# A change to a kernel

A Trainium2 kernel in Tile. Each change is traced through the code before it is run; then its result is given, and at the end why.

## The inputs

From the reference program:

~~~python
D_MODEL = 1024
BATCH = 1
SEQ = 256
DEPTH = 2
DEC_BATCH = 8
DEC_SEQ = 4
PAST_LEN = 1024
PAGE_SIZE = 128
N_META = 16
HEAD_DIM = 64
N_Q_HEADS = 8
N_KV_HEADS = 2
Q_PER_KV = N_Q_HEADS // N_KV_HEADS
ATTN_WIDTH = N_Q_HEADS * HEAD_DIM
KV_WIDTH = N_KV_HEADS * HEAD_DIM
WINDOW = 128
ATTN_BLOCK = 128
ROPE_THETA = 10000.0
D_RNN = D_MODEL
N_LRU_BLOCKS = 8
LRU_BLOCK = D_RNN // N_LRU_BLOCKS
CONV_W = 4
LRU_C = 8.0
D_FF = -(-8 * D_MODEL // (3 * 256)) * 256
LN_EPS = 1e-5
NEG_INF = -1e30
DEEPNORM_ALPHA = (2 * DEPTH) ** 0.25
DEEPNORM_BETA = (8 * DEPTH) ** -0.25
Q_END = ATTN_WIDTH
K_END = Q_END + KV_WIDTH
V_END = K_END + KV_WIDTH
XR_END = V_END + D_RNN
GATE_END = XR_END + D_RNN
GA_END = GATE_END + D_MODEL
D_IN = GA_END + D_MODEL
kernel_name = 'griffin_swa_sink_rglru_deepnorm_meta_step'
~~~

The reference program's inputs, by name, type and shape:

~~~text
x_prompt: float32 [1, 256, 1024]
x_sample: float32 [8, 4, 1024]
cache_win_k: float32 [2, 8, 128, 2, 64]
cache_win_v: float32 [2, 8, 128, 2, 64]
state_conv: float32 [2, 8, 3, 1024]
state_lru: float32 [2, 8, 1024]
meta_tokens: float32 [16, 1024]
w_in: float32 [2, 1024, 4864]
w_attn_proj: float32 [2, 512, 1024]
w_lru_proj: float32 [2, 1024, 1024]
w_out: float32 [2, 1024, 1024]
attn_sinks: float32 [2, 8]
conv_w: float32 [2, 4, 1024]
conv_b: float32 [2, 1024]
lru_wa: float32 [2, 8, 128, 128]
lru_ba: float32 [2, 1024]
lru_wx: float32 [2, 8, 128, 128]
lru_bx: float32 [2, 1024]
lru_lambda: float32 [2, 1024]
ln1_g: float32 [2, 1024]
ln1_b: float32 [2, 1024]
w_ffn_in: float32 [2, 1024, 5632]
w_ffn_out: float32 [2, 2816, 1024]
ln2_g: float32 [2, 1024]
ln2_b: float32 [2, 1024]
~~~

## The kernel

This version passes the check below.

~~~python
import functools
import itertools
import math
from contextlib import ExitStack
import concourse.bass as bass
import concourse.tile as tile
from concourse import mybir
F32 = mybir.dt.float32
F32R = mybir.dt.float32r
BF = mybir.dt.bfloat16
AF = mybir.ActivationFunctionType
OP = mybir.AluOpType
AX = mybir.AxisListType
D = 1024
T = 304
NMETA = 16
SEQ = 256
NP = NMETA + SEQ
NB = 8
NS = 4
WIN = 128
DFF = 2816
DEPTH = 2
ALPHA = (2 * DEPTH) ** 0.25
EPS = 1e-5
EXT = 3 + NP + 7 * NB
CW = EXT - 3
SAMP0 = NP + 3
NVEC = 12
CW0, CB, BA, BX, LAM, G1, B1, G2, B2 = 0, 4, 5, 6, 7, 8, 9, 10, 11
BIG = -8e30
PLAN = (
    dict(a0=10, ad=2, c0=14, cd=1, g0=18, gd=0.75, r=23.5, p0=29.5, pd=1, m0=33.5, sx=21.5, vt=8),
    dict(a0=12, ad=3.5, c0=13.5, cd=1.5, g0=16.5, gd=1.25, r=26, p0=26, pd=2.25, m0=30, sx=9, vt=8),
)
LRU_AT = {("ga", 3): 0, ("ga", 5): 1, ("ga", 7): 2, ("gate", 1): 3}
GROUP = (("k", 0), ("v", 0), ("q", 0), ("q", 1))
NWARM = 8
NC = 2
HOOK = 4
BEHIND = ((0, 3, 4, 5), (0, 4, 7, 9))
FINISH = ((), (), (), range(8), (), ())
PIECES = (0, 1, 2)
LO_POOL = frozenset()
ON_POOL = {("conv", 1), ("fo", 1), ("gb", 0), ("gg", 0), ("gg", 1), ("gh", 0), ("gh", 1), ("gh4", 0), ("radd", 1), ("sq", 1), ("sum", 0), ("sum", 1), ("x0", 0)}
TAIL = (0, 2, 3, 5, 4, 1, 6, 7)
POOL_OFF = (1, 3, 4, 6, 7)
POOL_MUL = (3, 4, 6, 7)
DVE_AFF = (1, 2, 4, 5, 7)
RAW, WB, SLOTS = 3, 5, 51
FPARTS = ((0, 8), (8, 14), (14, 22))
LAG = 1
NGA = (2, 2)
def ffn_order():
    order, due = [], {min(b + LAG, 22): (a, b) for a, b in FPARTS}
    for f in range(2, 23):
        if f in due:
            order.append(due[f])
        if f < 22:
            order.append(f)
    return order
def unit_list():
    units = []
    for l in range(DEPTH):
        def w_in(col):
            return [("w_in", l, k, col) for k in range(8)]
        for p in range(4):
            units.append(("m", [("w_in", l, k, c) for k in (2 * p, 2 * p + 1) for c in GROUP]))
        for t in (2, 3):
            units.append(("m", w_in(("q", t))))
        for t in range(NGA[l]):
            units.append(("m", w_in(("ga", t))))
        for t in range(8):
            units.append(("m", w_in(("xr", t))))
        for c in ("ga", "gate", "gl"):
            for t in range(NGA[l] if c == "ga" else 0, 8):
                units.append(("m", w_in((c, t))))
                j = LRU_AT.get((c, t))
                if j is not None:
                    units.append(("l", [("lru", l, 2 * j + i, w) for i in range(2) for w in range(2)]))
        for t in range(0, 8, 2):
            units.append(("m", [("ap", l, k, t + i) for i in range(2) for k in range(4)]))
        for t in range(8):
            units.append(("m", [("rp", l, k, t) for k in range(8)]))
        for t in range(8):
            units.append(("m", [("out", l, k, t) for k in range(8)]))
        for p in range(4):
            units.append(("m", [("fi", l, k, h * 22 + f) for k in (2 * p, 2 * p + 1) for f in (0, 1) for h in (0, 1)]))
        for f in ffn_order():
            if isinstance(f, tuple):
                units += [("m", [("fo", l, k, t) for k in range(*f)]) for t in range(8)]
            else:
                units += [("m", [("fi", l, k, h * 22 + f) for k in range(8)]) for h in range(2)]
    return units
def chunk_list(units):
    chunks, u = [], 0
    while u < len(units):
        c, n = [], 0
        while u < len(units) and n + len(units[u][1]) <= 16:
            n += len(units[u][1])
            c.append(u)
            u += 1
        chunks.append(c)
    return chunks
UNITS = unit_list()
CHUNKS = chunk_list(UNITS)
def trunk_kernel(ctx, tc, I, O):
    nc = tc.nc
    dve, act, pe, pool, sp = nc.vector, nc.scalar, nc.tensor, nc.gpsimd, nc.sync
    consts = ctx.enter_context(tc.tile_pool(name="consts", bufs=1))
    wpool = ctx.enter_context(tc.tile_pool(name="wpool", bufs=1))
    slots = ctx.enter_context(tc.tile_pool(name="slots", bufs=1))
    small = ctx.enter_context(tc.tile_pool(name="small", bufs=1))
    psum = ctx.enter_context(tc.tile_pool(name="psum", bufs=1, space=bass.MemoryType.PSUM))
    LA = WB - 1
    def slot(name, shape, dt=F32):
        n = 1
        for s in shape[1:]:
            n *= s
        assert n <= 2 * EXT, (name, shape)
        t = slots.tile([128, 2 * EXT], dt, name=name, tag="s", bufs=SLOTS)
        v = t[:, :n]
        if len(shape) == 3:
            v = v.rearrange("p (a b) -> p a b", a=shape[1])
        elif len(shape) == 4:
            v = v.rearrange("p (a b c) -> p a b c", a=shape[1], b=shape[2])
        return v
    def bank(name="ps"):
        return psum.tile([128, 512], F32, name=name, tag="p", bufs=8)
    def tiny(tag, n, dt=F32, bufs=4):
        return small.tile([128, n], dt, name=nm(tag), tag=tag, bufs=bufs)
    def on(key, l):
        return pool if (key, l) in ON_POOL else dve
    uid = [0]
    def nm(s):
        uid[0] += 1
        return f"{s}_{uid[0]}"
    offs, o = [], 0
    for c in CHUNKS:
        offs.append(o)
        o += 128 * 128 * sum(len(UNITS[u][1]) for u in c)
    chunk_of = {u: i for i, c in enumerate(CHUNKS) for u in c}
    raw, parts = {}, {}
    state = {"chunk": 0, "unit": 0}
    def load_chunk():
        i = state["chunk"]
        if i >= len(CHUNKS):
            return
        state["chunk"] += 1
        n = 128 * sum(len(UNITS[u][1]) for u in CHUNKS[i])
        t = wpool.tile([128, 2048], F32, name=f"raw{i}", tag="raw", bufs=RAW)
        src = bass.AP(tensor=I["wts"].tensor, offset=I["wts"].offset + offs[i], ap=[[n, 128], [1, n]])
        if i == 0:
            for a, b in ((0, 512), (512, 1024), (1024, n)):
                sp.dma_start(t[:, a:b], src[:, a:b])
                if a == 0:
                    for h in range(2):
                        sp.dma_start(xt[0][:, h], I["xT"][0][:, h])
                elif a == 512:
                    sp.dma_start(xt[1], I["xT"][1])
        elif i == 1:
            for a, b in ((0, 1024), (1024, n)):
                sp.dma_start(t[:, a:b], src[:, a:b])
        else:
            sp.dma_start(t[:, :n], src)
        raw[i] = t
    def prep(between=()):
        u = state["unit"]
        state["unit"] += 1
        kind, tiles = UNITS[u]
        i = chunk_of[u]
        o = 128 * sum(len(UNITS[x][1]) for x in CHUNKS[i] if x < u)
        n = 128 * len(tiles)
        if kind == "l":
            hi = slot(nm("lwh"), [128, n], F32R)
            lo = slot(nm("lwl"), [128, n], F32R)
        else:
            hi = wpool.tile([128, 1024], F32R, name=nm("wh"), tag="wh", bufs=WB)
            lo = wpool.tile([128, 1024], F32R, name=nm("wl"), tag="wl", bufs=WB)
        pieces = 2 if u in PIECES else 1
        for p in range(pieces):
            s = slice(p * n // pieces, (p + 1) * n // pieces)
            r = raw[i][:, o + s.start:o + s.stop]
            act.activation(hi[:, s], r, AF.Copy)
            (pool if u in LO_POOL else dve).tensor_sub(lo[:, s], r, hi[:, s].bitcast(F32))
            for f in between[p:p + 1]:
                f()
        parts[u] = (hi, lo)
        if u == CHUNKS[i][-1]:
            del raw[i]
            load_chunk()
    main_units = [u for u, x in enumerate(UNITS) if x[0] == "m"]
    order = {u: j for j, u in enumerate(main_units)}
    def ahead(u):
        j = min(order[u] + LA, len(main_units) - 1)
        while state["unit"] <= main_units[j]:
            prep()
    warm = slot("warm", [128, 512], BF)
    dve.memset(warm, 0.0)
    wps = bank("warmps")
    for _ in range(NWARM):
        pe.matmul(wps, warm[:, :128], warm, start=True, stop=True)
    xt = []
    for j in range(4):
        t = slot(f"xt{j}", [128, 2, T])
        xt.append(t)
    load_chunk()
    sp.dma_start(xt[2], I["xT"][2])
    load_chunk()
    sp.dma_start(xt[3], I["xT"][3])
    def const(name, shape, dt=F32, eng=None):
        t = consts.tile(shape, dt, name=name)
        (eng or sp).dma_start(t, I[name])
        return t
    load_chunk()
    identf = const("identf", [128, 128])
    identb = const("identb", [128, 128], BF)
    cvec = const("cvec", [128, DEPTH, NVEC, 8])
    sinks = const("sinks", [128, DEPTH, 9])
    mask1 = const("mask1", [128, 144], BF)
    mask2 = const("mask2", [128, 256], BF)
    mask0 = const("mask0", [16, 16], BF)
    masks = const("masks", [128, 2, 160], BF)
    stc = const("stc", [128, DEPTH, 8, NB, 3])
    sth = const("sth", [128, DEPTH, 8, NB])
    cache = {}
    def load_cache(l):
        for n, w in (("kc", WIN + NS), ("vc", 128)):
            for j in range(2):
                cache[n, j] = slot(nm(n), [128, 4, w])
        for j in range(2):
            sp.dma_start(cache["kc", j][:, :, :WIN], I["kcache"][l][:, 4 * j:4 * j + 4])
            sp.dma_start(cache["vc", j], I["vcache"][l][:, 4 * j:4 * j + 4])
    def load_rope():
        t = slot(nm("rope"), [128, 2, T])
        sp.dma_start(t, I["rope"])
        return t[:, 0, :], t[:, 1, :]
    ones = consts.tile([128, 128], F32, name="ones")
    dve.memset(ones, 1.0 / D)
    onesm = consts.tile([128, 128], F32, name="onesm")
    dve.memset(onesm, -1.0 / D)
    onesc = consts.tile([128, 128], F32, name="onesc")
    dve.memset(onesc, 1.0 / (128 * NC))
    eps = consts.tile([128, 1], F32, name="eps")
    dve.memset(eps, EPS)
    qblk = consts.tile([128, NB, 2, 4, NS], F32, name="qblk")
    dve.memset(qblk, 0.0)
    def vec(l, v, i):
        return cvec[:, l, v, i:i + 1]
    nsink = consts.tile([128, DEPTH, 9], F32, name="nsink")
    hb = consts.tile([128, DEPTH, 2, 8], F32, name="hb")
    sps = consts.tile([128, DEPTH, 8], F32, name="sps")
    ag = consts.tile([128, DEPTH, 4, 8], F32, name="ag")
    bch = consts.tile([128, DEPTH, 2, 8, 2], F32R, name="bch")
    bcl = consts.tile([128, DEPTH, 2, 8, 2], F32R, name="bcl")
    def derive():
        pool.tensor_scalar(nsink, sinks, -1.0, None, op0=OP.mult)
        pool.tensor_scalar(hb, cvec[:, :, BA:BX + 1, :], 0.5, None, op0=OP.mult)
        pool.tensor_scalar(ag, cvec[:, :, G1:B2 + 1, :], ALPHA, None, op0=OP.mult)
        for i, v in enumerate((B1, B2)):
            for j, w in enumerate((v, v - 1)):
                pool.tensor_copy(bch[:, :, i, :, j], cvec[:, :, w, :])
                pool.tensor_sub(bcl[:, :, i, :, j], cvec[:, :, w, :], bch[:, :, i, :, j].bitcast(F32))
        lam = cvec[:, :, LAM, :]
        w = consts.tile([128, 6, DEPTH, 8], F32, name="spw")
        e, z, z2, p, mx, sp_ = (w[:, i] for i in range(6))
        act.activation(e, lam, AF.Abs)
        act.activation(e, e, AF.Exp, scale=-1.0)
        pool.tensor_scalar(z, e, 2.0, None, op0=OP.add)
        dve.reciprocal(z, z)
        pool.tensor_mul(z, z, e)
        pool.tensor_mul(z2, z, z)
        pool.memset(p, 1.0 / 19)
        for n in range(17, 0, -2):
            pool.tensor_mul(p, p, z2)
            pool.tensor_scalar(p, p, 1.0 / n, None, op0=OP.add)
        pool.tensor_mul(p, p, z)
        pool.tensor_scalar(mx, lam, -1.0, 0.0, op0=OP.mult, op1=OP.max)
        pool.tensor_scalar(p, p, 2.0, None, op0=OP.mult)
        pool.tensor_add(sp_, p, mx)
        pool.tensor_scalar(sps, sp_, 2.0, None, op0=OP.mult)
    class Split:
        def __init__(self, name, width):
            self.name, self.width, self.pairs = name, width, {}
        def pair(self, j):
            if j not in self.pairs:
                self.pairs[j] = tuple(slot(nm(self.name + c), [128, 2, self.width], F32R) for c in "hl")
            return self.pairs[j]
        def at(self, k, cs):
            h, lo = self.pair(k // 2)
            return h[:, k % 2, cs], lo[:, k % 2, cs]
    class State:
        pass
    def split(parts, x, scale=None):
        h, lo = parts
        if scale is None:
            act.activation(h, x, AF.Copy)
            dve.tensor_sub(lo, x, h.bitcast(F32))
        else:
            act.activation(h, x, AF.Copy, scale=scale)
            dve.scalar_tensor_tensor(lo, x, scale, h.bitcast(F32), op0=OP.mult, op1=OP.subtract)
    def product(ps, n, u, i0, ks, xs, cs, start=True, stop=True):
        hi, lo = parts[u]
        for i, k in enumerate(ks):
            w = slice((i0 + i) * 128, (i0 + i + 1) * 128)
            xh, xl = xs.at(k, cs)
            first, last = start and i == 0, stop and i == len(ks) - 1
            pe.matmul(ps[:, :n], hi[:, w], xh, start=first, stop=False)
            pe.matmul(ps[:, :n], lo[:, w], xh, start=False, stop=False)
            pe.matmul(ps[:, :n], hi[:, w], xl, start=False, stop=last)
    X = []
    xs = Split("x", T)
    with tc.manual_schedule(engines={mybir.EngineType.Activation, mybir.EngineType.DVE}):
        def split_x(t):
            split(xs.at(t, slice(0, T)), xt[t // 2][:, t % 2, :])
        prep((lambda: split_x(0), lambda: split_x(1)))
        for t in range(2, 8):
            if t % 2 == 0:
                prep()
            split_x(t)
    def first_x():
        for j in range(4):
            x = slot(nm("X"), [128, 2, T])
            on("x0", 0).tensor_scalar(x, xt[j], ALPHA, None, op0=OP.mult)
            X.append(x)
        derive()
    un = iter(main_units)
    def job(name, n, src, cs, ks=range(8), fills=()):
        u = next(un)
        ahead(u)
        ps = bank(nm(name))
        ks, h = list(ks), (len(ks) + 1) // 2
        product(ps, n, u, 0, ks[:h], src, cs, stop=False)
        for f, a in fills:
            f(*a)
        product(ps, n, u, h, ks[h:], src, cs, start=False)
        return ps
    def grouped(name, cols, src, between=None):
        bs = [bank(nm(name)) for _ in cols]
        for p in range(4):
            u = next(un)
            ahead(u)
            hi, lo = parts[u]
            for i in range(2):
                k = 2 * p + i
                if k == HOOK and between is not None:
                    between()
                w = [slice((4 * i + c) * 128, (4 * i + c + 1) * 128) for c in range(4)]
                for c, (ccs, n) in enumerate(cols):
                    xh, xl = src.at(k, ccs)
                    pe.matmul(bs[c][:, :n], hi[:, w[c]], xh, start=k == 0, stop=False)
                    pe.matmul(bs[c][:, :n], lo[:, w[c]], xh, start=False, stop=False)
                for c, (ccs, n) in enumerate(cols):
                    xh, xl = src.at(k, ccs)
                    pe.matmul(bs[c][:, :n], hi[:, w[c]], xl, start=False, stop=k == 7)
        return bs
    before = R = off = fold = None
    for l in range(DEPTH):
        c0 = 0 if l == 0 else NMETA
        W = T - c0
        cs = slice(c0, T)
        allc = slice(0, T)
        last_layer = l == DEPTH - 1
        qr = [slot(nm("qr"), [128, 2, T]) for _ in range(2)]
        kr = slot(nm("kr"), [128, T])
        vt = slot(nm("vt"), [128, T])
        vz = slot(nm("vz"), [128, 2, 2, 128])
        v0 = slot(nm("v0"), [128, 2, 128])
        pool.memset(vz, 0.0)
        pool.memset(v0[:, 0], 0.0)
        cos, sin = load_rope()
        load_cache(l)
        def unfold(ps, n, ccs, out=None):
            if fold is None:
                return ps[:, :n]
            t = slot(nm("un"), [128, n])
            c2 = tiny("c2", 2)
            dve.tensor_copy(c2, ps[:, n:n + 2])
            dve.scalar_tensor_tensor(t, off[:, ccs], c2[:, 1:], ps[:, :n], op0=OP.mult, op1=OP.add)
            dve.tensor_mul(t, t, R[:, ccs])
            out = t if out is None else out
            act.activation(out, t, AF.Identity, bias=c2[:, :1])
            return out
        def rope(ps, out, ccs, n):
            ps = unfold(ps, n, ccs)
            sw = slot(nm("sw"), [128, T])
            for a, b in ((0, 32), (32, 0), (64, 96), (96, 64)):
                act.activation(sw[a:a + 32, :n], ps[b:b + 32, :n], AF.Copy)
            dve.tensor_mul(out, ps[:, :n], cos[:, ccs])
            on("sin", l).tensor_mul(sw[:, :n], sw[:, :n], sin[:, ccs])
            on("radd", l).tensor_add(out, out, sw[:, :n])
        def evac_k(ps):
            rope(ps, kr, allc, T)
            pool.dma_start(O["wkp"][l], kr[:, 144:272])
            for j in range(2):
                k = cache["kc", j]
                act.activation(k[:, :, WIN:], kr[:, NP + 16 * j:NP + 16 * j + 16].rearrange("p (b s) -> p b s", b=4), AF.Copy)
                pool.dma_start(O["wks"][l][:, 4 * j:4 * j + 4], k[:, :, NS:])
        def evac_v(ps):
            if fold is None:
                act.activation(vt, ps[:, :T], AF.Copy)
            else:
                unfold(ps, T, allc, vt)
        def v_turn():
            p = bank(nm("vT"))
            p3 = p.rearrange("p (a b) -> p a b", a=4)
            for j, (a, b) in enumerate(((0, 16), (16, 144), (144, 272), (272, 304))):
                pe.transpose(p3[:b - a, j, :], vt[:, a:b], identf)
            for g in range(2):
                d = slice(64 * g, 64 * g + 64)
                act.activation(vz[:, :, g, d], p3[:, 1:3, d], AF.Copy)
                act.activation(v0[32 * g:32 * g + 16, 0, d], p3[:16, 0, d], AF.Copy)
                pool.dma_start(O["wvp"][l][:, d], vz[:, 1, g, d])
            act.activation(v0[:32, 1, :], p3[:32, 3, :], AF.Copy)
            pool.dma_start(O["wvn"][l], v0[:32, 1, :])
            for j in range(2):
                pool.dma_start(O["wvs"][l][:, 4 * j:4 * j + 4], cache["vc", j][NS:])
        attn = Split("at", T)
        VN = v0[:, 1, :]
        BLK = {
            0: dict(q0=0, nq=16, keys=(0, 16), mask=mask0, first=True, v=()),
            1: dict(q0=16, nq=128, keys=(0, 144), mask=mask1, first=True, v=(0,)),
            2: dict(q0=144, nq=128, keys=(16, 272), mask=mask2, first=False, v=(0, 1)),
        }
        class Unit:
            stages = ("scores", "turn", "values")
            def __init__(self, b, ts):
                self.B, self.ts, self.nt = BLK[b], ts, len(ts)
            def scores(self):
                B, nt = self.B, self.nt
                nq, (k0, k1) = B["nq"], B["keys"]
                nk = k1 - k0
                p3 = [bank(nm("sc"))[:nq, :].rearrange("p (a b) -> p a b", a=nt)[:, :, :nk] for _ in range(2)]
                for p in p3:
                    pe.matmul(p, identb[:nq, :nq], B["mask"][:nq, None, :].to_broadcast([nq, nt, nk]),
                              start=True, stop=False, skip_group_check=True)
                for a, t in enumerate(self.ts):
                    for g in range(2):
                        gs = slice(64 * g, 64 * g + 64)
                        pe.matmul(p3[g][:, a, :], qr[t // 2][gs, t % 2, B["q0"]:B["q0"] + nq], kr[gs, k0:k1],
                                  start=False, stop=True, skip_group_check=True)
                w = tiny("aw", 40).rearrange("p (n g t) -> p n g t", n=5, g=2)[:nq, :, :, :nt]
                mx, neg, rs, es, rec = (w[:, n] for n in range(5))
                sk = nsink[:nq, l, :8].rearrange("p (g t) -> p g t", g=2)[:, :, self.ts[0]:self.ts[0] + nt]
                for g in range(2):
                    dve.tensor_reduce(mx[:, g], p3[g], axis=AX.X, op=OP.max)
                dve.scalar_tensor_tensor(neg, mx, -0.125, sk, op0=OP.mult, op1=OP.min)
                dve.tensor_sub(es, neg, sk)
                act.activation(es, es, AF.Exp)
                self.P = [slot(nm("P"), [128, nt, nk]) for _ in range(2)]
                for g in range(2):
                    for a in range(nt):
                        act.activation(self.P[g][:nq, a, :], p3[g][:, a, :], AF.Exp, bias=neg[:, g, a:a + 1],
                                       scale=0.125, accum_out=rs[:, g, a:a + 1])
                dve.tensor_add(es, es, rs)
                dve.reciprocal(rec, es)
                for g in range(2):
                    P = self.P[g][:nq]
                    dve.tensor_mul(P, P, rec[:, g, :, None].to_broadcast([nq, nt, nk]))
            def turn(self):
                B, nt = self.B, self.nt
                nq, nf, nv = B["nq"], 16 * B["first"], len(B["v"])
                n = nt * nq
                if nf:
                    self.F = slot(nm("PF"), [128, n])
                    pool.memset(self.F[:48], 0.0)
                self.PT = []
                for g in range(2):
                    p = bank(nm("pt"))
                    for j in range(nv):
                        for a in range(nt):
                            pe.transpose(p[:, j * n + a * nq:j * n + (a + 1) * nq],
                                         self.P[g][:nq, a, nf + 128 * j:nf + 128 * (j + 1)], identf[:nq, :nq])
                    if nf:
                        for a in range(nt):
                            pe.transpose(p[:16, nv * n + a * nq:nv * n + (a + 1) * nq], self.P[g][:nq, a, :16],
                                         identf[:nq, :nq])
                        act.activation(self.F[32 * g:32 * g + 16], p[:16, nv * n:(nv + 1) * n], AF.Copy)
                    if nv:
                        x = slot(nm("PT"), [128, nv, n])
                        act.activation(x, p[:, :nv * n].rearrange("p (a b) -> p a b", a=nv), AF.Copy)
                        self.PT.append(x)
            def values(self):
                B, nt = self.B, self.nt
                nq, q0 = B["nq"], B["q0"]
                o = bank(nm("o"))[:, :nt * nq]
                todo = [(vz[:, v, g, :], self.PT[g][:, j]) for j, v in enumerate(B["v"]) for g in range(2)]
                if B["first"]:
                    todo.append((v0[:48, 0, :], self.F[:48]))
                for i, (v, x) in enumerate(todo):
                    pe.matmul(o, v, x, start=i == 0, stop=i == len(todo) - 1)
                o = o.rearrange("p (a b) -> p a b", a=nt)
                for i in range(0, nt, 2):
                    split([x[:, :, q0:q0 + nq] for x in attn.pair(self.ts[i] // 2)], o[:, i:i + 2])
        class Sample:
            stages = ("scores", "turn", "values", "back")
            def scores(self):
                for g in range(2):
                    gs = slice(64 * g, 64 * g + 64)
                    for j in range(2):
                        act.activation(qblk[gs, :, g, 2 * j:2 * j + 2, :].rearrange("p b t s -> p t b s"),
                                       qr[j][gs, :, NP:].rearrange("p t (b s) -> p t b s", b=NB), AF.Copy)
                qf = qblk.rearrange("p b g t s -> p (b g t s)")
                ps = bank(nm("ss"))
                p3 = ps[:, :320].rearrange("p (a b) -> p a b", a=2)
                pe.matmul(p3, identb, masks, start=True, stop=False, skip_group_check=True)
                for h in range(2):
                    pe.matmul(p3[:, h, 128:], qf[:, h * 128:(h + 1) * 128], kr[:, NP:],
                              start=False, stop=True, skip_group_check=True)
                for b in range(NB):
                    r = slice(32 * (b % 4), 32 * (b % 4) + 32)
                    pe.matmul(p3[r, b // 4, :128], qf[:, b * 32:(b + 1) * 32], cache["kc", b // 4][:, b % 4, :WIN],
                              start=False, stop=True, skip_group_check=True)
                w = tiny("sw", 8)
                self.w = w
                dve.tensor_reduce(w[:, 0:2], p3, axis=AX.X, op=OP.max)
                dve.tensor_scalar(w[:, 2:4], w[:, 0:2], -0.125, nsink[:, l, 8:9], op0=OP.mult, op1=OP.min)
                self.P = slot(nm("sP"), [128, 2, 160])
                for h in range(2):
                    act.activation(self.P[:, h, :], p3[:, h, :], AF.Exp, bias=w[:, 2 + h:3 + h], scale=0.125,
                                   accum_out=w[:, 4 + h:5 + h])
                dve.tensor_scalar(w[:, 6:8], w[:, 2:4], sinks[:, l, 8:9], None, op0=OP.add)
                act.activation(w[:, 6:8], w[:, 6:8], AF.Exp)
            def turn(self):
                w = self.w
                dve.tensor_add(w[:, 4:6], w[:, 4:6], w[:, 6:8])
                dve.reciprocal(w[:, 4:6], w[:, 4:6])
                p = bank(nm("spt"))
                p3 = p.rearrange("p (a b) -> p a b", a=4)
                self.PT = slot(nm("sPT"), [128, 4, 128])
                for h in range(2):
                    pe.transpose(p3[:, h, :], self.P[:, h, :128], identf)
                    pe.transpose(p3[:32, 2 + h, :], self.P[:, h, 128:], identf)
                act.activation(self.PT[:, :2], p3[:, :2], AF.Copy)
                act.activation(self.PT[:32, 2:], p3[:32, 2:], AF.Copy)
            def values(self):
                p = bank(nm("so"))
                p3 = p[:, :256].rearrange("p (a b) -> p a b", a=2)
                for h in range(2):
                    pe.matmul(p3[:, h, :], self.PT[:32, 2 + h, :], VN[:32, :],
                              start=h == 0, stop=False, skip_group_check=True)
                for b in range(NB):
                    r = slice(32 * (b % 4), 32 * (b % 4) + 32)
                    pe.matmul(p3[r, b // 4, :], self.PT[:, b // 4, r], cache["vc", b // 4][:, b % 4, :],
                              start=False, stop=True, skip_group_check=True)
                self.O = slot(nm("sO"), [128, 2, 128])
                dve.tensor_mul(self.O, p3, self.w[:, 4:6, None].to_broadcast([128, 2, 128]))
            def back(self):
                p = bank(nm("sot"))
                for h in range(2):
                    pe.transpose(p[:, h * 128:(h + 1) * 128], self.O[:, h, :], identf)
                for g in range(2):
                    gs = slice(64 * g, 64 * g + 64)
                    for j in range(2):
                        src = p[gs, :256].rearrange("p (b g t s) -> p g t b s", b=NB, g=2, t=4)[:, g, 2 * j:2 * j + 2]
                        split([x[gs, :, NP:].rearrange("p t (b s) -> p t b s", b=NB) for x in attn.pair(j)], src)
        au = [Unit(1, (0, 1)), Unit(1, (2, 3)), Unit(2, (0, 1)), Unit(2, (2, 3))]
        if l == 0:
            au.insert(0, Unit(0, (0, 1, 2, 3)))
        au.insert(2, Sample())
        ext, xc, ta, tb, tv, gel = {}, {}, {}, {}, {}, {}
        xcs, rec = Split("xc", CW), Split("rec", T)
        cso = small.tile([128, 8, 27], F32, name=nm("cso"), tag="cso", bufs=1)
        hso = small.tile([128, 8, 9], F32, name=nm("hso"), tag="hso", bufs=1)
        lru_u = {l: [u for u in range(len(UNITS)) if UNITS[u][0] == "l" and UNITS[u][1][0][1] == l]}
        last_act = [None]
        def evac_xr(ps, t):
            j, i = divmod(t, 2)
            if i == 0:
                ext[j] = slot(nm("ext"), [128, 2, EXT])
                pool.memset(ext[j][:, :, 0:3], 0.0)
                pool.tensor_copy(ext[j][:, :, SAMP0:].rearrange("p a (b s) -> p a b s", b=NB)[:, :, :, 0:3],
                                 stc[:, l, 2 * j:2 * j + 2])
            e = ext[j][:, i]
            act.activation(e[:, 3:SAMP0], ps[:, :NP], AF.Copy)
            act.activation(e[:, SAMP0:].rearrange("p (b s) -> p b s", b=NB)[:, :, 3:],
                           ps[:, NP:T].rearrange("p (b s) -> p b s", b=NB), AF.Copy)
            if i == 1:
                pool.tensor_copy(cso[:, 2 * j:2 * j + 2, 0:3], ext[j][:, :, SAMP0 - 3:SAMP0])
                pool.tensor_copy(cso[:, 2 * j:2 * j + 2, 3:].rearrange("p a (b s) -> p a b s", b=NB),
                                 ext[j][:, :, SAMP0:].rearrange("p a (b s) -> p a b s", b=NB)[:, :, :, 4:])
                if j == 3:
                    pool.dma_start(O["cso"][l], cso)
        def conv(t):
            j, i = divmod(t, 2)
            if i == 0:
                xc[j] = slot(nm("xc"), [128, 2, CW])
            e, y = ext[j][:, i], xc[j][:, i]
            on("conv", l).tensor_scalar(y, e[:, 0:CW], vec(l, CW0, t), vec(l, CB, t), op0=OP.mult, op1=OP.add)
            for n in range(1, 4):
                dve.scalar_tensor_tensor(y, e[:, n:n + CW], vec(l, CW0 + n, t), y, op0=OP.mult, op1=OP.add)
            split(xcs.at(t, slice(0, CW)), y)
        def gates(t):
            j, i = divmod(t, 2)
            if i == 0:
                ta[j] = slot(nm("ta"), [128, 2, CW])
                tb[j] = slot(nm("tb"), [128, 2, CW])
                tv[j] = slot(nm("tv"), [128, 2, CW])
            hi, lo = parts[lru_u[l][j]]
            pp = []
            for w in range(2):
                p = bank(nm("rg"))
                ws = slice((2 * i + w) * 128, (2 * i + w + 1) * 128)
                xh, xl = xcs.at(t, slice(0, CW))
                pe.matmul(p[:, :CW], hi[:, ws], xh, start=True, stop=False)
                pe.matmul(p[:, :CW], lo[:, ws], xh, start=False, stop=False)
                pe.matmul(p[:, :CW], hi[:, ws], xl, start=False, stop=True)
                pp.append(p)
            a, b, v = ta[j][:, i], tb[j][:, i], tv[j][:, i]
            act.activation(a, pp[0][:, :CW], AF.Tanh, scale=0.5, bias=hb[:, l, 0, t:t + 1])
            act.activation(v, pp[1][:, :CW], AF.Tanh, scale=0.5, bias=hb[:, l, 1, t:t + 1])
            on("gb", l).tensor_scalar(b, a, 1.0, sps[:, l, t:t + 1], op0=OP.add, op1=OP.mult)
            if i == 1:
                act.activation(ta[j], tb[j], AF.Exp, scale=-2.0)
                last_act[0] = act.activation(tb[j], tb[j], AF.Tanh)
            dve.scalar_tensor_tensor(v, v, 1.0, xc[j][:, i], op0=OP.add, op1=OP.mult)
        def root():
            with tc.issue_after(last_act[0].ins):
                for j in range(4):
                    act.activation(tb[j], tb[j], AF.Sqrt, scale=0.25)
        def post(j):
            a, b, v = ta[j], tb[j], tv[j]
            dve.scalar_tensor_tensor(b, a, 1.0, b, op0=OP.add, op1=OP.mult)
            on("bv", l).tensor_mul(v, b, v)
            dve.memset(a[:, :, SAMP0 - 1:CW:7], 0.0)
            dve.tensor_copy(v[:, :, SAMP0 - 1:CW:7], sth[:, l, 2 * j:2 * j + 2, :])
            for i in range(2):
                dve.tensor_tensor_scan(b[:, i], a[:, i], v[:, i], 0.0, op0=OP.mult, op1=OP.add)
            pool.tensor_copy(hso[:, 2 * j:2 * j + 2, 0:1], b[:, :, NP - 1:NP])
            pool.tensor_copy(hso[:, 2 * j:2 * j + 2, 1:], b[:, :, SAMP0 + 3::7])
            if j == 3:
                pool.dma_start(O["hso"][l], hso)
        def evac_gate(ps, t):
            j, i = divmod(t, 2)
            if i == 0:
                gel[j] = slot(nm("gel"), [128, 2, T])
            act.activation(gel[j][:, i, cs], ps[:, :W], AF.Gelu_apprx_tanh)
        def merge_rec(j):
            g, h = gel[j], tb[j]
            on("gh", l).tensor_mul(g[:, :, c0:NP], g[:, :, c0:NP], h[:, :, c0:NP])
            g4 = g[:, :, NP:].rearrange("p a (b s) -> p a b s", b=NB)
            for i in range(2):
                hv = bass.AP(tensor=h.tensor, offset=h[:, i, SAMP0:].offset, ap=[list(h.ap[0]), [7, NB], [1, NS]])
                on("gh4", l).tensor_mul(g4[:, i], g4[:, i], hv)
            split([x[:, :, cs] for x in rec.pair(j)], g[:, :, cs])
        tga, tgl = {}, {}
        def evac_tanh(store, ps, t):
            j, i = divmod(t, 2)
            if i == 0:
                store[j] = slot(nm("tg"), [128, 2, T])
            y = store[j][:, i, cs]
            if fold is None:
                act.activation(y, ps[:, :W], AF.Tanh, scale=0.5)
            else:
                c2 = tiny("c2", 2)
                dve.tensor_copy(c2[:, 1:], ps[:, W + 1:W + 2])
                dve.tensor_scalar(c2[:, :1], ps[:, W:W + 1], 0.5, None, op0=OP.mult)
                dve.scalar_tensor_tensor(y, off[:, cs], c2[:, 1:], ps[:, :W], op0=OP.mult, op1=OP.add)
                dve.tensor_mul(y, y, R[:, cs])
                act.activation(y, y, AF.Tanh, scale=0.5, bias=c2[:, :1])
        fill = {}
        def at(s, f, *a):
            fill.setdefault(math.floor(2 * s) / 2, []).append((f, a))
        P = PLAN[l]
        at(P["vt"], v_turn)
        steps = [(P["a0"] + i * P["ad"] + d, -n, getattr(u, x))
                 for i, u in enumerate(au) for n, (d, x) in enumerate(zip(BEHIND[l], u.stages))]
        for s, _, f in sorted(steps, key=lambda e: e[:2]):
            at(s, f)
        for t in range(8):
            at(P["c0"] + t * P["cd"], conv, t)
            at(P["g0"] + t * P["gd"], gates, t)
        at(P["r"], root)
        for j in range(4):
            at(P["p0"] + P["pd"] * j, post, j)
            at(P["m0"] + P["pd"] * j, merge_rec, j)
        def finish_x(xs, ts):
            for t in ts:
                z = X[t // 2][:, t % 2, :]
                h, lo = xs.at(t, allc)
                g, b = vec(l - 1, G2, t), vec(l - 1, B2, t)
                on("fo", l).tensor_add(z, z, off)
                on("fr", l).tensor_mul(z, z, R)
                act.activation(h, z, AF.Identity, scale=g, bias=b)
                dve.tensor_scalar(z, z, g, b, op0=OP.mult, op1=OP.add)
                dve.tensor_sub(lo, z, h.bitcast(F32))
        def scale_x():
            for j in range(4):
                on("sx", l).tensor_scalar(X[j], X[j], ALPHA, None, op0=OP.mult)
        nb = 0 if fold is None else 2
        first = xs if fold is None else fold
        fall, fcs = slice(0, T + nb), slice(c0, T + nb)
        def outer_spread():
            nonlocal R, off
            if l > 0:
                R, off = before.spread()
        bs = grouped("g", ((fall, T + nb),) * 2 + ((fcs, W + nb),) * 2, first, outer_spread)
        if l == 0:
            first_x()
        if l > 0:
            xs = Split("x", T)
            at(P["sx"], scale_x)
        evacs = [lambda: evac_k(bs[0]), lambda: evac_v(bs[1])]
        evacs += [lambda t=t: rope(bs[2 + t], qr[0][:, t, cs], cs, W) for t in range(2)]
        evacs += [lambda t=t: rope(job("q", W + nb, first, fcs), qr[1][:, t, cs], cs, W) for t in range(2)]
        for f, ts in zip(evacs, FINISH):
            f()
            if l > 0:
                finish_x(xs, ts)
        for t in range(NGA[l]):
            evac_tanh(tga, job("ga", W + nb, first, fcs), t)
        fold = None
        jobs = [("xr", t) for t in range(8)] + [("ga", t) for t in range(NGA[l], 8)]
        jobs += [("gate", t) for t in range(8)] + [("gl", t) for t in range(8)]
        for s, (name, t) in enumerate(jobs, 6 + NGA[l]):
            for f, a in fill.get(s, []):
                f(*a)
            ccs, n = (allc, T) if name == "xr" else (cs, W)
            ps = job(name, n, xs, ccs, fills=fill.get(s + 0.5, ()))
            if name == "xr":
                evac_xr(ps, t)
            elif name == "gate":
                evac_gate(ps, t)
            else:
                evac_tanh(tga if name == "ga" else tgl, ps, t)
        for t in range(8):
            if t % 2 == 0:
                u = next(un)
                ahead(u)
            ps = bank(nm("ap"))
            product(ps, W, u, 4 * (t % 2), range(4), attn, cs)
            g = tga[t // 2][:, t % 2, cs]
            dve.scalar_tensor_tensor(g, g, 1.0, ps[:, :W], op0=OP.add, op1=OP.mult)
        mg = Split("mg", T)
        for t in range(8):
            ps = job("rp", W, rec, cs)
            g = tgl[t // 2][:, t % 2, cs]
            dve.scalar_tensor_tensor(g, g, 1.0, ps[:, :W], op0=OP.add, op1=OP.mult)
            on("gg", l).tensor_add(g, g, tga[t // 2][:, t % 2, cs])
            h, lo = mg.at(t, cs)
            act.activation(h, g, AF.Copy, scale=0.5)
            dve.scalar_tensor_tensor(lo, g, 0.5, h.bitcast(F32), op0=OP.mult, op1=OP.subtract)
        def residual(src, ks, norm):
            for t in range(8):
                ps = job("rs", W, src, cs, ks)
                z = X[t // 2][:, t % 2, cs]
                if norm is not None:
                    norm.before(t)
                dve.tensor_add(z, z, ps[:, :W])
                if norm is not None:
                    norm.take(t)
        class Norm:
            def __init__(self, g=None, bh=None, bl=None):
                self.g, self.d, self.cols = g, None, (cs, W)
                if g is not None:
                    self.d = Split("d", T + 2)
                    self.bs = bh, bl
            def before(self, t):
                if t == NC:
                    cm = bank(nm("cm"))
                    pe.matmul(cm[:, :W], onesc, self.first, start=True, stop=True)
                    self.c = slot(nm("c"), [128, W])
                    act.activation(self.c, cm[:, :W], AF.Copy)
                    self.sum = slot(nm("acc"), [128, W])
                    dve.scalar_tensor_tensor(self.sum, self.c, -float(NC), self.first, op0=OP.mult, op1=OP.add)
            def take(self, t):
                z = X[t // 2][:, t % 2, cs]
                if t == 1:
                    self.first = slot(nm("acc"), [128, W])
                    dve.tensor_add(self.first, X[0][:, 0, cs], z)
                elif 1 < t < NC:
                    dve.tensor_add(self.first, self.first, z)
                if t >= NC:
                    self.center(t - NC)
                if t == 7:
                    for k in range(8 - NC, 8):
                        self.center(k)
            def center(self, t):
                z = X[t // 2][:, t % 2, cs]
                dve.tensor_sub(z, z, self.c)
                if self.d is not None:
                    if t % 2 == 0:
                        for x, b in zip(self.d.pair(t // 2), self.bs):
                            pool.tensor_copy(x[:, :, T:], b[:, t:t + 2].bitcast(F32))
                    split(self.d.at(t, cs), z, vec(l, self.g, t))
                e = slot(nm("e"), [128, W])
                act.activation(e, z, AF.Square)
                if t == 6:
                    act.activation(tiny("pre", 1), e[:, :1], AF.Sqrt)
                late = t == 7 and self.d is None
                if t >= NC and not late:
                    on("sum", l).tensor_add(self.sum, self.sum, z)
                if t == 0:
                    self.sq = e
                elif late:
                    self.e = e
                else:
                    on("sq", l).tensor_add(self.sq, self.sq, e)
            def spread(self, side=()):
                cs, W = self.cols
                mp, vp = bank(nm("mean")), bank(nm("var"))
                if self.d is None:
                    pe.matmul(mp[:, :W], onesm, self.sum, start=True, stop=False)
                    pe.matmul(mp[:, :W], onesm, X[3][:, 1, cs], start=False, stop=True)
                    pe.matmul(vp[:, :W], ones, self.sq, start=True, stop=False)
                    pe.matmul(vp[:, :W], ones, self.e, start=False, stop=True)
                else:
                    pe.matmul(mp[:, :W], onesm, self.sum, start=True, stop=True)
                    pe.matmul(vp[:, :W], ones, self.sq, start=True, stop=True)
                off = self.c
                act.activation(off, mp[:, :W], AF.Copy)
                R = slot(nm("R"), [128, W])
                act.activation(R, mp[:, :W], AF.Square)
                side = iter(side)
                for f in itertools.islice(side, 1):
                    f()
                dve.tensor_sub(R, vp[:, :W], R)
                act.activation(R, R, AF.Sqrt, bias=eps)
                for f in side:
                    f()
                dve.reciprocal(R, R)
                return R, off
        n1 = Norm(G1, bch[:, l, 0], bcl[:, l, 0])
        residual(mg, range(8), n1)
        d = n1.d
        dcs = slice(c0, T + 2)
        inner = Split("f", T)
        def swiglu(f, b1, b2):
            c2 = tiny("c2", 4)
            t1 = slot(nm("u"), [128, 2, W])
            for i, b in enumerate((b1, b2)):
                dve.tensor_copy(c2[:, 2 * i:2 * i + 2], b[:, W:W + 2])
                dve.scalar_tensor_tensor(t1[:, i], off, c2[:, 2 * i + 1:2 * i + 2], b[:, :W], op0=OP.mult, op1=OP.add)
            dve.tensor_mul(t1, t1, R[:, None, :].to_broadcast([128, 2, W]))
            act.activation(t1[:, 0], t1[:, 0], AF.Silu, bias=c2[:, :1])
            dve.scalar_tensor_tensor(t1[:, 1], t1[:, 1], c2[:, 2:3], t1[:, 0], op0=OP.add, op1=OP.mult)
            split(inner.at(f, cs), t1[:, 1])
        def next_x(t):
            z = X[t // 2][:, t % 2, cs]
            on("no", l).tensor_add(z, z, off)
            on("nr", l).tensor_mul(z, z, R)
            act.activation(z, z, AF.Identity, scale=ag[:, l, 0, t:t + 1], bias=ag[:, l, 1, t:t + 1])
        def inner_spread():
            nonlocal R, off
            R, off = n1.spread()
        bs = grouped("g", ((dcs, W + 2),) * 4, d, inner_spread)
        for f in range(2):
            swiglu(f, *bs[2 * f:2 * f + 2])
        n2 = Norm() if last_layer else Norm(G2, bch[:, l, 1], bcl[:, l, 1])
        for f in ffn_order():
            if isinstance(f, tuple):
                residual(inner, range(*f), n2 if f[1] == 22 else None)
                continue
            swiglu(f, job("f", W + 2, d, dcs), job("f", W + 2, d, dcs))
            if f < 6:
                next_x(2 * (f - 2))
                next_x(2 * (f - 2) + 1)
        before, fold = n2, n2.d
        if last_layer:
            with tc.manual_schedule(engines={mybir.EngineType.Activation, mybir.EngineType.DVE, mybir.EngineType.Pool}):
                def shift(t):
                    z = X[t // 2][:, t % 2, cs]
                    (pool if t in POOL_OFF else dve).tensor_add(z, z, n2.c)
                R, off = n2.spread([functools.partial(shift, t) for t in range(8)])
                for i, t in enumerate(TAIL):
                    z = X[t // 2][:, t % 2, cs]
                    g, b = vec(l, G2, t), vec(l, B2, t)
                    (pool if t in POOL_MUL else dve).tensor_mul(z, z, R)
                    if t in DVE_AFF:
                        dve.tensor_scalar(z, z, g, b, op0=OP.mult, op1=OP.add)
                    else:
                        act.activation(z, z, AF.Identity, scale=g, bias=b)
                    if t < 2:
                        sp.dma_start(O["y"][0][:, t], z)
                    elif t ^ 1 in TAIL[:i]:
                        sp.dma_start(O["y"][t // 2], X[t // 2][:, :, cs])
def pack_weights(w_in, w_ap, w_rp, w_out, wa, wx, w_fi, w_fo):
    import numpy as np
    base = {"k": 512, "v": 640, "xr": 768, "gate": 1792, "ga": 2816, "gl": 3840}
    def tile_of(t):
        name, l, k, c = t
        if name == "w_in":
            rows = w_in[l, k * 128:(k + 1) * 128]
            if c[0] == "q":
                a = c[1] * 64
                return np.concatenate([rows[:, a:a + 64], rows[:, a + 256:a + 320]], 1)
            a = base[c[0]] + 128 * c[1]
            return rows[:, a:a + 128]
        if name == "lru":
            return (wa, wx)[c][l, k]
        if name == "ap":
            a = k * 64
            rows = np.concatenate([w_ap[l, a:a + 64], w_ap[l, a + 256:a + 320]], 0)
            return rows[:, c * 128:(c + 1) * 128]
        w = {"rp": w_rp, "out": w_out, "fi": w_fi, "fo": w_fo}[name]
        return w[l, k * 128:(k + 1) * 128, c * 128:(c + 1) * 128]
    out = []
    for c in CHUNKS:
        out.append(np.concatenate([tile_of(t) for u in c for t in UNITS[u][1]], 1).reshape(-1))
    return np.concatenate(out)
def constants():
    import numpy as np
    import ml_dtypes
    bf = ml_dtypes.bfloat16
    pos = np.concatenate([np.arange(NP), np.tile(1024 + np.arange(NS), NB)]).astype(np.float32)
    inv = (np.float32(10000.0) ** (-np.arange(32, dtype=np.float32) / np.float32(32))).astype(np.float32)
    ang = pos[None, :] * inv[:, None]
    c, s = np.cos(ang).astype(np.float32), np.sin(ang).astype(np.float32)
    rope = np.stack([np.tile(c, (4, 1)), np.concatenate([-s, s, -s, s], 0)], 1)
    q, k = np.arange(128)[:, None], np.arange(128)[None, :]
    def m(valid):
        return np.where(valid, 0.0, BIG).astype(bf)
    c0 = np.arange(16)[None, :]
    mask1 = np.concatenate([m(c0 > q - 112), m(k <= q)], 1)
    mask2 = np.concatenate([m(k > q), m(k <= q)], 1)
    mask0 = m(c0 <= np.arange(16)[:, None])
    row = np.arange(128)
    s_, b4 = row % 4, row // 32
    ms = []
    for h in range(2):
        old = k > s_[:, None]
        j = np.arange(32)
        new = ((j // 4)[None, :] == (4 * h + b4)[:, None]) & ((j % 4)[None, :] <= s_[:, None])
        ms.append(m(np.concatenate([old, new], 1)))
    return dict(rope=rope, identf=np.eye(128, dtype=np.float32), identb=np.eye(128, dtype=np.float32).astype(bf),
                mask1=mask1, mask2=mask2, mask0=mask0, masks=np.stack(ms, 1))
def kernel(x_prompt, x_sample, cache_win_k, cache_win_v, state_conv, state_lru, meta_tokens, w_in,
           w_attn_proj, w_lru_proj, w_out, attn_sinks, conv_w, conv_b, lru_wa, lru_ba, lru_wx, lru_bx,
           lru_lambda, ln1_g, ln1_b, w_ffn_in, w_ffn_out, ln2_g, ln2_b):
    import numpy as np
    import concourse.bacc as bacc
    from concourse.bass_utils import run_bass_kernel_spmd
    A = np.asarray
    ca = np.ascontiguousarray
    x = np.concatenate([A(meta_tokens), A(x_prompt)[0], A(x_sample).reshape(NB * NS, D)], 0)
    def cols(v):
        return A(v).reshape(DEPTH, 8, 128).transpose(2, 0, 1)
    cw = A(conv_w)
    vecs = [cols(cw[:, n]) for n in range(4)] + [cols(v) for v in (
        conv_b, lru_ba, lru_bx, lru_lambda, ln1_g, ln1_b, ln2_g, ln2_b)]
    sk = A(attn_sinks)
    rows = np.tile(np.repeat(np.arange(8), NS), 4)
    sinks = np.concatenate([np.broadcast_to(sk[None], (128, DEPTH, 8)), sk[:, rows].T[:, :, None]], 2)
    feeds = dict(
        wts=pack_weights(*(A(w) for w in (w_in, w_attn_proj, w_lru_proj, w_out, lru_wa, lru_wx, w_ffn_in, w_ffn_out))),
        xT=ca(x.T.reshape(4, 2, 128, T).transpose(0, 2, 1, 3)),
        cvec=ca(np.stack(vecs, 2)),
        sinks=ca(sinks),
        stc=ca(A(state_conv).reshape(DEPTH, NB, 3, 8, 128).transpose(4, 0, 3, 1, 2)),
        sth=ca(A(state_lru).reshape(DEPTH, NB, 8, 128).transpose(3, 0, 2, 1)),
        kcache=ca(A(cache_win_k).reshape(DEPTH, NB, WIN, 128).transpose(0, 3, 1, 2)),
        vcache=ca(A(cache_win_v).reshape(DEPTH, NB, WIN, 128).transpose(0, 2, 1, 3)),
        **constants())
    feeds = {n: ca(a) for n, a in feeds.items()}
    outs = dict(y=(4, 128, 2, T - NMETA), wkp=(DEPTH, 128, WIN), wvp=(DEPTH, WIN, 128),
                wks=(DEPTH, 128, NB, WIN), wvs=(DEPTH, WIN - NS, NB, 128), wvn=(DEPTH, NB * NS, 128),
                cso=(DEPTH, 128, 8, 27), hso=(DEPTH, 128, 8, 9))
    nc = bacc.Bacc("TRN2", target_bir_lowering=False, num_devices=1)
    I = {n: nc.dram_tensor(f"in_{n}", a.shape, mybir.dt.from_np(a.dtype), kind="ExternalInput").ap()
         for n, a in feeds.items()}
    O = {n: nc.dram_tensor(f"out_{n}", s, F32, kind="ExternalOutput").ap() for n, s in outs.items()}
    with tile.TileContext(nc) as tc:
        with ExitStack() as ctx:
            trunk_kernel(ctx, tc, I, O)
    r = run_bass_kernel_spmd(nc, [{f"in_{n}": a for n, a in feeds.items()}], core_ids=[0])
    got = {n: A(r.results[0][f"out_{n}"]) for n in outs}
    y = got["y"].transpose(3, 0, 2, 1).reshape(T - NMETA, D)
    wkp = got["wkp"].transpose(0, 2, 1).reshape(DEPTH, 1, WIN, 2, 64)
    wvp = got["wvp"].reshape(DEPTH, 1, WIN, 2, 64)
    wks = got["wks"].transpose(0, 2, 3, 1).reshape(DEPTH, NB, WIN, 2, 64)
    wvs = np.concatenate([got["wvs"].transpose(0, 2, 1, 3), got["wvn"].reshape(DEPTH, NB, NS, 128)], 2)
    cso, hso = got["cso"], got["hso"]
    conv = cso.transpose(0, 3, 2, 1).reshape(DEPTH, 27, D)
    hh = hso.transpose(0, 3, 2, 1).reshape(DEPTH, 9, D)
    return (ca(y[:SEQ].reshape(1, SEQ, D)), ca(y[SEQ:].reshape(NB, NS, D)), ca(wkp), ca(wvp),
            ca(conv[:, None, :3]), ca(hh[:, None, 0]), ca(wks),
            ca(wvs.reshape(DEPTH, NB, WIN, 2, 64)), ca(conv[:, 3:].reshape(DEPTH, NB, 3, D)), ca(hh[:, 1:]))
~~~

## The check

Each version is built for the chip and then run in the instruction-level simulator with its race detector on. The run must end, and the outputs must be finite and agree with the reference within bounds. A version can fail by a data race, a semaphore race, a deadlock, NaN or inf, wrong values, a read of memory that it has not written, or a refusal by the build. The simulator fills memory that was never written with NaN and refuses most reads of bytes that still belong to an earlier tile. Tile gives a tile its slot at its first write; tiles of one tag take their slots in the order in which the code first writes them, while other ready work may be reordered; a deadlock over slots is found when the kernel is built.

## Change 1, to the kernel above

~~~diff
--- before.py
+++ after.py
@@ -31,9 +31,10 @@
 BIG = -8e30
 PLAN = (
     dict(a0=10, ad=2, c0=14, cd=1, g0=18, gd=0.75, r=23.5, p0=29.5, pd=1, m0=33.5, sx=21.5, vt=8),
-    dict(a0=12, ad=3.5, c0=13.5, cd=1.5, g0=16.5, gd=1.25, r=26, p0=26, pd=2.25, m0=30, sx=9, vt=8),
+    dict(a0=12, ad=3.5, c0=13.5, cd=1.5, g0=16.5, gd=1.25, r=26, p0=26, pd=2.25, m0=30, sx=11, vt=10),
 )
-LRU_AT = {("ga", 3): 0, ("ga", 5): 1, ("ga", 7): 2, ("gate", 1): 3}
+LRU_AT = ({("ga", 3): 0, ("ga", 5): 1, ("ga", 7): 2, ("gate", 1): 3},
+          {("xr", 7): 0, ("ga", 5): 1, ("ga", 7): 2, ("gate", 1): 3})
 GROUP = (("k", 0), ("v", 0), ("q", 0), ("q", 1))
 NWARM = 8
 NC = 2
@@ -50,7 +51,7 @@
 RAW, WB, SLOTS = 3, 5, 51
 FPARTS = ((0, 8), (8, 14), (14, 22))
 LAG = 1
-NGA = (2, 2)
+NGA = (2, 4)
 def ffn_order():
     order, due = [], {min(b + LAG, 22): (a, b) for a, b in FPARTS}
     for f in range(2, 23):
@@ -70,12 +71,10 @@
             units.append(("m", w_in(("q", t))))
         for t in range(NGA[l]):
             units.append(("m", w_in(("ga", t))))
-        for t in range(8):
-            units.append(("m", w_in(("xr", t))))
-        for c in ("ga", "gate", "gl"):
+        for c in ("xr", "ga", "gate", "gl"):
             for t in range(NGA[l] if c == "ga" else 0, 8):
                 units.append(("m", w_in((c, t))))
-                j = LRU_AT.get((c, t))
+                j = LRU_AT[l].get((c, t))
                 if j is not None:
                     units.append(("l", [("lru", l, 2 * j + i, w) for i in range(2) for w in range(2)]))
         for t in range(0, 8, 2):
~~~

### Trace

1. The diff, hunk by hunk.
 - `PLAN[1]`: `sx` 9 to 11 and `vt` 8 to 10, which are keys of `fill` in layer 1.
 - `LRU_AT` becomes a tuple per layer; entry 1 drops `("ga", 3)` and gains `("xr", 7)`. It touches the places of the LRU weight units.
 - `NGA` becomes `(2, 4)`. It touches unit order, the pre-loop `evac_tanh` trips, the job list and its start number, and slots for `tga` and `ext`.
 - `unit_list` folds the `xr` loop into the `c` loop and reads `LRU_AT[l]`.

2. Does weight order still match job order? Layer 0: `range(NGA[l] if c == "ga" else 0, 8)` gives xr 0..7, ga 2..7, gate, gl. `LRU_AT[0]` holds no xr key, so the list is as before. Layer 1: four grouped units, q2, q3, ga0..ga3, xr0..xr7, lru 0, ga4, ga5, lru 1, ga6, ga7, lru 2, gate0, gate1, lru 2·3, and so on. The consumer takes four in `grouped`, two `job("q", ...)`, `for t in range(NGA[l])` for ga0..3, then `jobs` of xr 0..7, `range(NGA[l], 8)` for ga 4..7, gate, gl. The sequences agree. Four lru units exist for layer 1, j = 0..3 in order, so `lru_u[1][j]` is right; without the xr key, j = 0 would have vanished, since ga3 is no longer visited by that loop.

3. Do chunks and host packing change? Formerly the sizes were xr 8x8, ga2, ga3, then lru 0 of four tiles. Now they are ga2, ga3, xr 8x8, then lru 0. Ten units of eight tiles precede it in both cases, so `CHUNKS` have the same sizes and offsets, and `pack_weights` walks the same `UNITS` by name. DMA lengths hold.

4. Are all fill keys met? `enumerate(jobs, 6 + NGA[l])` starts at 10 in layer 1. There are 8 + 4 + 8 + 8 = 28 jobs, so s runs 10..37, with halves to 37.5. Keys: `vt` 10, `sx` 11, attention from 12 to the last values at 12 + 14 + 7 = 33, conv 13.5..24, gates 16.5..25, root 26, post 26..32.5, merge 30..36.5. The lowest is 10 and the highest 36.5. An unmoved `vt` of 8 would have been skipped silently; 10 is read by `fill.get(s, [])` on the first trip. Nothing is dropped.

5. Does each filler find its inputs? xr t now runs at s = 10 + t.
 - conv(0) at 13.5 needs `ext[0]` row 0, made at 10. conv(2) at 16.5 needs xr2 at 12. conv(7) at 24 needs xr7 at 17. All are traced earlier.
 - gates(0) at 16.5 follows conv(0). gates(1) at 17.75 floors to 17.5, after conv(1) at 15. gates(4) at 21.5 follows conv(4) at 19.5. gates(7) at 25 follows conv(7) at 24.
 - `v_turn` at 10 precedes the first values at 19.

6. Is `parts[lru_u[1][0]]` filled before gates(0)? `ahead` prepares through the fourth main unit ahead, lru units in between included. Lru 0 sits between xr7 (s 17) and ga4 (s 18), so the job at 14 prepares it. Lru 1 sits before ga6 (s 20) and is prepared at 16, for gates(2) at 19. Lru 2 sits before gate0 (s 22) and is prepared at 18, for 21.5. Lru 3 sits before gate2 (s 24) and is prepared at 20, for 24. The lines `while state["unit"] <= main_units[j]: prep()` settle this.

7. ga2 and ga3 now go through the folded path. `job("ga", W + nb, first, fcs)` uses `first = fold`, the split `d`, with n = 290 and columns 16..306. `d` is `Split("d", T + 2)`, width 306, and columns T and T+1 were written for every even t in `center`. The bank holds 512 fp32, so 290 fits. `evac_tanh` sees `fold` not None, because `fold = None` stands after the loop, and reads `ps[:, W:W + 1]` and `ps[:, W + 1:W + 2]`, columns 288 and 289, both written. For t = 2, i = 0 allocates `tga[1]`; t = 3 writes its second row. The arithmetic is off times the second column, plus ps, times R, then bias: the formula that is equal to projecting the normalized x. Weights come from `w_in` ga tiles 2 and 3. Half-scaling of `c2[:, :1]` matches `scale=0.5`.

8. Are `off` and `R` still whole for those two trips? They are last rebound in `outer_spread`; the next rebinding is `inner_spread`, much later. Their slots are released only after their last accessor, which now includes ga3. `finish_x` reads them earlier and writes X, not them.

9. Could scaling X at 11 come too early or late? `FINISH[3] = range(8)` runs `finish_x` during the evacuations, before any ga job. `scale_x` follows in trace order and precedes `residual`, the next reader. Dependencies are tracked, so the DVE writes are ordered.

10. Can 51 slots deadlock? In code order, just before s = 10: X 4, d 8, off and R 2, qr 2, kr, vt, vz, v0 4, cache 4, xs 8, tga 2 make 34, plus one or two temporaries; `rope` was last read by the q ropes. That is well under 51.
 At 16.5: X 4, qr 2, kr, vz, v0 3, cache 4, xs 8, tga 2, ext 1..3 three, xc and xcs for j = 0, 1 six, lru weights 0 and 1 four, ta, tb, tv 3, unit 1's P 2, unit 0's F and PT 3 make 44.

11. Later peaks: before, tga[1] appeared at 16, and the ext tiles at 8, 10, 12, 14; now tga[1] appears before 10 and ext at 10, 12, 14, 16, with the same frees at 15, 18, 21, 24. After 17 the sets of live tiles coincide with those of the earlier version, whose later events keep their s. No new peak arises there. The `wh`/`wl` ring of five sees the same order of sizes and lookahead.

12. PSUM: each extra early ga job takes one bank of the eight and drains it in its own `evac_tanh`. At `v_turn` one bank is taken and read out. No bank is held across more jobs than before. The `c2` tag of four small buffers gets two more short-lived tiles, each consumed within its call.

13. Weighing: every moved read has its writer earlier, and the keys, unit order and chunks agree. The riskiest new access is ga2/ga3 reading `d`, `off` and `R` in the folded form; it is closed by `fold = None` standing after the loop, and by the columns T and T+1 written in `center`. The slot count at 16.5 leaves room. The forecast is a pass.

Verdict before the run: it passes the check (chance of passing: 95 in 100).

### Result

The version passed the check. It also gave the right result on a Trainium2 chip.

## Why change 1 passed

A near version read memory that it had not written, or went out of bounds:

~~~text
RuntimeError: Attempt to read data for sbuf tensor v0_681_5230 (id: 603) accessed memory that's potentially conflicting with
  - fh_525_4047 (line 120, 
~~~

From that version to this one:

~~~diff
--- before.py
+++ after.py
@@ -32,5 +32,5 @@
 PLAN = (
     dict(a0=10, ad=2, c0=14, cd=1, g0=18, gd=0.75, r=23.5, p0=29.5, pd=1, m0=33.5, sx=21.5, vt=8),
-    dict(a0=12, ad=3.5, c0=13.5, cd=1.5, g0=16.5, gd=1.25, r=26, p0=26, pd=2.25, m0=30, sx=9, vt=8),
+    dict(a0=12, ad=3.5, c0=13.5, cd=1.5, g0=16.5, gd=1.25, r=26, p0=26, pd=2.25, m0=30, sx=11, vt=10),
 )
 LRU_AT = ({("ga", 3): 0, ("ga", 5): 1, ("ga", 7): 2, ("gate", 1): 3},
~~~

Raising `NGA` to `(2, 4)` makes the layer-1 loop `enumerate(jobs, 6 + NGA[l])` start at 10 instead of 8. It reads the fill table only through `fill.get(s, [])` and `fill.get(s + 0.5, ())`, so a key below 10 never runs and nothing complains at that point. The line that keeps it right is `sx=11, vt=10`.

The near version differs only there: it kept `sx=9, vt=8`. Both entries were lost in layer 1. Without `v_turn`, `v0[:, 1, :]` is never written, because only `v0[:, 0]` gets `pool.memset`. `Sample.values` then reads `VN[:32, :]`. The message names `v0` as read and `fh`, the high half of `Split("f", T)`, as the earlier tile still in those bytes. The reader is likely that matmul; the cut message does not name it. The loss of `scale_x` would leave X without `ALPHA` (not run apart from this stop).

In the kernel before the change, `NGA[1]` of 2 started the loop at 8, which met both keys. The rule comes from the code; the message shows its consequence.

The other half also fits: `("xr", 7)` replaces `("ga", 3)`, which the later loop no longer visits.

The trace in hindsight. Step 4 decided it: s runs 10..37 in layer 1, keys run from 10 to 36.5, and the old `vt` of 8 would be skipped; the near run bears that out. `sx` 9 would be skipped as well, which step 4 does not mention. One slip: step 2 writes "gate0, gate1, lru 2·3"; the unit after gate1 is lru 3 alone, and lru 2 follows ga7, as step 6 has it. Recounted and sound: 28 jobs, 290 columns, 34 slots before 10, 44 by the end of trip 16 (43 while the 16.5 fillers run, since `evac_xr` takes `ext[3]` after `job` returns), and the lookahead preparing lru 0 at 14. The result settles the slot doubt of steps 10 and 11 and the folded reads of step 7.

To carry over. When a change moves work in front of a loop whose start number depends on its count, compare every key of the schedule table with the new first index, since a lookup by `get` drops earlier keys without an error. Check too that any item keyed to a moved iteration still has an iteration that visits it.
